# A change to a kernel

A Trainium2 kernel in raw Bass. Each change is traced through the code before it is run; then its result is given, and at the end why.

## The inputs

From the reference program:

~~~python
D_MODEL = 1024
BATCH = 1
SEQ = 512
DEPTH = 1
A_HEADS = 8
A_KV_HEADS = 2
A_HEAD_DIM = 64
WINDOW = 128
BLOCK = 128
N_BUCKETS = 32
MAX_DISTANCE = 128
B_HEADS = 4
B_KEY_DIM = 64
B_VAL_DIM = 128
B_RANK = 16
GATE_TAU = 16.0
CHUNK = 64
N_GROUPS = 4
EXPERTS_PER_GROUP = 8
TOP_K = 2
D_EXPERT = 256
EPS = 1e-6
NEG_INF = -1e30
IN_SPLITS = (
    A_HEADS * A_HEAD_DIM,
    A_KV_HEADS * A_HEAD_DIM,
    A_KV_HEADS * A_HEAD_DIM,
    B_HEADS * B_KEY_DIM,
    B_HEADS * B_KEY_DIM,
    B_HEADS * B_VAL_DIM,
    B_HEADS * B_VAL_DIM,
    B_RANK,
    D_MODEL,
    D_MODEL,
)
IN_WIDTH = sum(IN_SPLITS)
kernel_name = "hybrid_swa_gla_hier_moe_encoder"
_drawn_inputs = setup_inputs
def setup_inputs(seed: int = 0) -> dict:
    key = jax.random.key(seed)
    ks = jax.random.split(key, 22)
    f32 = jnp.float32
    def nrm(k, shape, scale):
        return jax.random.normal(k, shape, f32) * scale
    bk = B_HEADS * B_KEY_DIM
    return {
        "x": nrm(ks[0], (BATCH, SEQ, D_MODEL), 1.0),
        "w_in": nrm(ks[1], (DEPTH, D_MODEL, IN_WIDTH), D_MODEL ** -0.5),
        "rel_bias": nrm(ks[2], (N_BUCKETS, A_HEADS), 0.5),
        "attn_sink": nrm(ks[3], (DEPTH, A_HEADS), 0.5),
        "gla_wr_fwd": nrm(ks[4], (DEPTH, B_RANK, bk), B_RANK ** -0.5),
        "gla_br_fwd": nrm(ks[5], (DEPTH, bk), 0.1),
        "gla_wr_bwd": nrm(ks[6], (DEPTH, B_RANK, bk), B_RANK ** -0.5),
        "gla_br_bwd": nrm(ks[7], (DEPTH, bk), 0.1),
        "gla_norm": 1.0 + nrm(ks[8], (DEPTH, B_VAL_DIM), 0.01),
        "w_branch_a": nrm(ks[9], (DEPTH, A_HEADS * A_HEAD_DIM, D_MODEL), (A_HEADS * A_HEAD_DIM) ** -0.5),
        "w_branch_b": nrm(ks[10], (DEPTH, B_HEADS * B_VAL_DIM, D_MODEL), (B_HEADS * B_VAL_DIM) ** -0.5),
        "w_out": nrm(ks[11], (DEPTH, D_MODEL, D_MODEL), D_MODEL ** -0.5),
        "norm_mix": 1.0 + nrm(ks[12], (DEPTH, D_MODEL), 0.01),
        "norm_ffn": 1.0 + nrm(ks[13], (DEPTH, D_MODEL), 0.01),
        "router_group_w": nrm(ks[14], (DEPTH, D_MODEL, N_GROUPS), D_MODEL ** -0.5),
        "router_group_b": nrm(ks[15], (DEPTH, N_GROUPS), 0.01),
        "router_expert_w": nrm(ks[16], (DEPTH, D_MODEL, N_GROUPS * EXPERTS_PER_GROUP), D_MODEL ** -0.5),
        "router_expert_b": nrm(ks[17], (DEPTH, N_GROUPS * EXPERTS_PER_GROUP), 0.01),
        "expert_w_gate": nrm(ks[18], (DEPTH, N_GROUPS, EXPERTS_PER_GROUP, D_MODEL, D_EXPERT), D_MODEL ** -0.5),
        "expert_w_up": nrm(ks[19], (DEPTH, N_GROUPS, EXPERTS_PER_GROUP, D_MODEL, D_EXPERT), D_MODEL ** -0.5),
        "expert_w_down": nrm(ks[20], (DEPTH, N_GROUPS, EXPERTS_PER_GROUP, D_EXPERT, D_MODEL), D_EXPERT ** -0.5),
        "norm_final": 1.0 + nrm(ks[21], (D_MODEL,), 0.01),
    }
def setup_inputs(seed=0):
    import zlib
    import numpy as np
    out = dict(_drawn_inputs(seed))
    spreads = {}
    factors = {'attn_sink': 28.272,
     'gla_br_bwd': 2.861,
     'gla_norm': 17.917,
     'router_group_b': 44.267,
     'router_expert_b': 14.642,
     'norm_final': 30.056,
     'rel_bias': 2.855,
     'norm_ffn': 4.923}
    for name, (base, spread) in spreads.items():
        noise = np.random.default_rng([zlib.crc32(name.encode()), seed]).standard_normal(out[name].shape)
        drawn = base * np.exp(spread * noise) if base else spread * noise
        out[name] = __import__('jax').numpy.asarray(drawn.astype(out[name].dtype))
    for name, factor in factors.items():
        out[name] = (out[name] * factor).astype(out[name].dtype)
    return out
~~~

## The kernel

This version passes the check below. Parts that the changes do not touch are left out, as marked.

~~~python
import math
from contextlib import ExitStack
import numpy as np
import concourse.bass as bass
from concourse import mybir
F32 = mybir.dt.float32
F32R = mybir.dt.float32r
BF16 = mybir.dt.bfloat16
I32 = mybir.dt.int32
U32 = mybir.dt.uint32
ALU = mybir.AluOpType
ACT = mybir.ActivationFunctionType
AX = mybir.AxisListType.X
P = 128
SEQ = 512
D = 1024
NT = SEQ // P
KC = D // P
# ... lines 19 to 38 left out
GW = TOKW // NGRP
GATE_A, GATE_B = TOK0 + TOKW, TOK0 + TOKW + D
SLOTS = 64
PAIRS = EXPERTS // 2
LAST = PAIRS - 2
ROUNDS = SEQ // SLOTS
NOWHERE = 2 * SEQ * 2
_at = 0
CONST = {}
# ... lines 48 to 89 left out
def hybrid_encoder(nc, x, w_in, rel_bias, attn_sink, wr_f, br_f, wr_b, br_b, gla_norm, w_a, w_b, w_out,
# ... lines 91 to 96 left out
    with ctx:
# ... lines 98 to 101 left out
        def place_at(at, name, width, dt=F32):
            with ExitStack() as gap:
                if at:
                    gap.enter_context(nc.sbuf_tensor(f"below_{name}", [P, at], F32))
                return gap.enter_context(nc.sbuf_tensor(name, [P, width], dt))
# ... lines 107 to 111 left out
        K = {n: cst[:, a:b] for n, (a, b) in CONST.items()}
# ... lines 113 to 127 left out
        place = sb("place", [P, 2 * NT])
        by_pair = sb("by_pair", [P, 2 * NT, PAIRS], F32R)[:, :, :]
        pi = sb("pi", [P, 5, 2 * NT], I32)
        UNIT = float(2 ** 23)
        pf = sb("pf", [P, 2, 2 * NT])
        wts = sb("wts", [P, 2, NT])
        ztab, gtab = sb("ztab", [P, P], I32), sb("gtab", [P, P], I32)
# ... lines 135 to 167 left out
        JOBW = KC * GW
# ... lines 169 to 215 left out
        hnT = v3(place_at(0, "hnT", KC * 512), 512)
        TURNED = ((0, 1), (2, 3), (4, 5), (3, 5))
        hot = place_at(D, "hot", 2 * NT * P, F32R)[:, :].rearrange("p (k n) -> p k n", k=2 * NT)
        SMALL = XL
# ... lines 220 to 230 left out
        both_halves = place_at(YA + 2 * WSLOT + D + SEQ, "both_halves", NG + EXPERTS)
# ... lines 232 to 245 left out
        EXTRA = (7, 8, 9, 4, 5, 6)
# ... lines 247 to 259 left out
        assert all(arrived[LAST - 1, m_] == 128 for m_ in range(3)) and (LAST - 1) % 4 == 1
        xg_in, xg_extra, xg_last = (place_at(a_, n_, D)[:, :] for a_, n_ in
                                    ((XL + D, "xg"), (MG, "xg_extra"), (YA + WSLOT + (NT - 1) * 2 * D, "xg_last")))
# ... lines 263 to 268 stand in the diff
        gfin = place_at(YA + WSLOT + NT * 2 * D, "gfin", D)[:, :]
        junk3 = place_at(YA + WSLOT + NT * 2 * D + D, "squares3", D)
        ylast = [[place_at(MG + (2 * i_ + j_) * D, f"ylast{i_}{j_}", D, F32R)[:, :] for j_ in range(2)] for i_ in range(2)]
        spare = YA + WSLOT + NT * 2 * D + 2 * D
        owner = v3(place_at(spare, "owner", 2 * SEQ, F32R), SEQ)
        two_rows = place_at(spare + 2 * SEQ, "two_rows", P // 2)[:, :]
        assert spare + 2 * SEQ + P // 2 <= YA + 2 * WSLOT
# ... lines 276 to 280 left out
        TABLE, WEIGHTS = slice(256, 384), slice(384, 512)
        wtab = place_at(SMALL + 768 + 4 * NT, "slot_weights", P)[:, :]
        dealt = place_at(SMALL + 768 + 4 * NT, "dealt_slots", P)[:, :]
        lastw = place_at(SMALL + 768 + 4 * NT + P, "last_tokens", 3 + 2 * NT)
        tokf, rel4, wcol = lastw[:, 0:2], v3(lastw[:, 2:2 + 2 * NT], NT), lastw[:, 2 + 2 * NT:3 + 2 * NT]
        bank = [ctx.enter_context(nc.psum_tensor(f"bank{i}", [P, 512], F32)) for i in range(4)]
        mid_rows = ctx.enter_context(nc.psum_tensor("mid_rows", [P, D], F32))
# ... lines 288 to 293 left out
        names = """ident_in const_in norm_in onehot_in small_in rows_in0 rows_in1 rows_in2 rows_in3 v_out toep_in res_in gain_in
# ... lines 295 to 301 left out
            hT_done hnT_outA hnT_outD rl_done lt_out rl_out rexp_in rexp_done selb_done cb_done rank_done hot_done first_done cnt_done tabs_done act_done
# ... lines 303 to 328 left out
        def job_view(w, J):
            n = {"q": 256, "k": P, "tok": GW}[jobs[J][0]]
            at = (J % 2) * JOBW
# ... lines 332 to 362 left out
        def weights(n, m, e, a, b):
            at = ring[EXTRA[2 * m + e] if n is None else place_of[n, m, e]]
# ... lines 365 to 395 left out
        def _(sp):
# ... lines 397 to 413 left out
            def load_first(cs, sem):
                at = TOK0 + GW * jobs[0][1]
                sp.dma_start(raw1_view(cs.start // 4)[:, cs.start % 4:(cs.stop - 1) % 4 + 1, :],
                             w_rows[:, cs, at:at + GW]).then_inc(sem, 16)
            load_rows(0)
            sp.dma_start(K["ident"], c_mat[:, IDENT:IDENT + P]).then_inc(s["ident_in"], 16)
# ... lines 420 to 425 left out
            for k in range(2, 2 * len(jobs)):
# ... lines 427 to 441 left out
                else:
                    at = K0 if what[0] == "k" else TOK0 + GW * what[1]
                    n = P if what[0] == "k" else GW
                    sp.dma_start(dst, w_rows[:, cs, at:at + n]).then_inc(raw1_in[k % RAWS], 16)
            def load_unit(u):
# ... lines 447 to 450 left out
                if kind == "gate":
                    at = (GATE_A, GATE_B)[side] + P * j
                    sp.dma_start(dst.rearrange("p (c n) -> p c n", c=KC), w_rows[:, :, at:at + P]).then_inc(to, 16)
# ... lines 454 to 522 left out
            sp.wait_ge(s["rl_done"], 4)
            load_part(21)
            sp.wait_ge(s["rl_done"], 6)
# ... lines 526 to 531 stand in the diff
            load_part(22)
            def used(m, n):
                sp.wait_ge(s[("g_done", "u2_done", "dn_done")[m]], (n + 2, n + 1, 2 * (n + 1))[m])
# ... lines 535 to 575 left out
        def _(pool):
# ... lines 577 to 580 left out
            def inverse_root(dst, sums, n):
                nc.gpsimd.tensor_scalar(dst, sums, 1.0 / n, EPS, ALU.mult, ALU.add).then_inc(s["mean_done"], 1)
# ... lines 583 to 613 left out
            pool.wait_ge(s["hT_done"], 2 * NT)
            nc.gpsimd.memset(xg_in, 0.0).then_inc(s["zeroed"], 1)
            pool.wait_ge(s["zeroed"], 8)
            def gather(t, n, k, prev, to=None):
# ... lines 618 to 624 stand in the diff
                                        bounds_check=SEQ - 1, oob_is_err=False).then_inc(s[f"gathered{k}"], 16)
            def scatter(t, n, k):
                pool.wait_ge(s["y_outA"], n + 2)
                nc.gpsimd.tensor_copy(zcol[:, k:k + 1], ztab[:, bass.ds(t, 1)]).then_inc(s["zcol_done"], 1)
                pool.wait_ge(s["y_outD"], n + 2)
                pool.sem_inc(s["pool_step"], 1)
                pool.wait_ge(s["zcol_done"], n + 1)
                pool.sem_inc(s["pool_step"], 1)
                pool.indirect_dma_start(out=z_dram, out_offset=bass.IndirectOffsetOnAxis(ap=zcol[:, k:k + 1], axis=0),
                                        in_=y_sb, in_offset=None,
                                        bounds_check=2 * SEQ - 1, oob_is_err=False).then_inc(s[f"scattered{k}"], 16)
            def first_gather(k):
                pool.indirect_dma_start(out=xg[k], out_offset=None, in_=hn_dram,
                                        in_offset=bass.IndirectOffsetOnAxis(ap=gtab[:, k:k + 1], axis=0),
# ... lines 639 to 645 stand in the diff
                    gather(n + 2, n + 2, n % 2, True)
                else:
                    pool.wait_ge(s["dn_done"], 2 * (LAST - 1))
# ... lines 649 to 655 left out
            with pool.If(again > 0):
                pool.wait_ge(s["tabs_done"], 3)
                pool.sem_inc(s["pool_step"], 1)
                done = pool.alloc_register("pool_pairs_done")
                pool.reg_mov(done, 0)
                with pool.Fori(0, ROUNDS - 1) as r:
                    with pool.Fori(0, PAIRS) as j:
                        act_ = pool.value_load(acti[0:1, bass.ds(PAIRS * r + j, 1)], min_val=0, max_val=1)
                        with pool.If(act_ > 0):
                            dv = pool.snap(done, min_val=0, max_val=P)
                            n = LAST + dv
                            pool.wait_ge(s["xt_done"], 2 * n)
                            pool.sem_inc(s["pool_step"], 1)
# ... lines 669 to 671 left out
                            pool.sem_inc(s["pool_step"], 1)
                            pool.reg_add(done, done, 1)
            pool.sem_inc(s["moe_done"], 1)
# ... lines 675 to 678 left out
        def _(pe):
            mm = nc.tensor.matmul
            def tr(out_, in_):
                n = in_.shape[0]
                return nc.tensor.transpose(out_, in_, K["ident"][0:n, 0:n])
# ... lines 684 to 689 left out
            def turn_x(t):
                pe.wait_ge(s["xn_done"], t + 1)
                if t == NT - 1:
                    pe.wait_ge(s["xl_done"], 2)
                for c in range(KC):
                    if t == 2 and c == 4:
                        pe.wait_ge(s["gcol_done"], 1)
                    ins = tr(bank[XB[t][c // 4]][:, (c % 4) * P:(c % 4 + 1) * P], x_in[:, t, c * P:(c + 1) * P])
                    if c % 4 == 3:
                        ins.then_inc(s["xT_done"], 1)
# ... lines 700 to 707 left out
            tr(bank[KC - 1][:, 0:KC], g8).then_inc(s["gc_done"], 1)
# ... lines 709 to 757 left out
            mm(bank[5][0:HEADS, :], relb, onehot, start=True, stop=True).then_inc(s["v_done"], 1)
# ... lines 759 to 772 left out
            def logits(i):
# ... lines 774 to 784 left out
                qs, ks = slice(b * P, (b + 1) * P), slice(kb[0] * P, (kb[-1] + 1) * P)
                mm(out_, q2[:, h, qs], kh[:, kv, ks], start=True, stop=False)
                mm(out_, q2[:, h, qs], kl[:, kv, ks], start=False, stop=True).then_inc(s["lg_done"], 1)
# ... lines 788 to 852 left out
            def low_rank(b):
# ... lines 854 to 857 left out
                mm(bank[ZB[b]][:, :], rT[0:96, b * P:(b + 1) * P], wr3[0:96, :], start=True, stop=True).then_inc(s["z_done"], 1)
            def whole_decay(b):
                pe.wait_ge(s["la_done"], NT + 2)
                for h in range(GH):
                    at = (h * NT + b) * 2
# ... lines 863 to 907 left out
            def outputs(b):
# ... lines 909 to 916 left out
                for h in range(GH):
# ... lines 918 to 920 left out
                    ins = mm(o[:, cols], qdT[:, h, b * P:(b + 1) * P], st[:, b, cols], start=False, stop=True,
                             skip_group_check=True)
# ... lines 923 to 953 left out
            def keep_busy(n):
                for _ in range(n):
                    mm(bank[0][:, :], onesb[:, :], cst[:, IDENT:IDENT + 256].bitcast(BF16), start=True, stop=True, skip_group_check=True)
            def project(k, c):
                ts, ns = slice((k // 2) * P, (k // 2 + 1) * P), slice((k % 2) * 512, (k % 2 + 1) * 512)
# ... lines 959 to 976 left out
                project(k, KC - 2)
                project(k, KC - 1).then_inc(s["wo_done"], 1)
# ... lines 979 to 992 stand in the diff
                    ins = mm(bank[LT_BANK[t0]][at:at + NG + EXPERTS, ts], rw[:, c, :], hnT[:, c, ts],
                             start=(c < 2), stop=(c >= KC - 2), skip_group_check=True)
                ins.then_inc(s["rl_done"], 1)
            def token_major(t0, t1, n):
# ... lines 997 to 999 left out
                for t in range(t0, t1):
                    ins = mm(bank[1 if t < 2 else 3][:, t * (NG + EXPERTS):(t + 1) * (NG + EXPERTS)], turned_lg[0:BOTH, t * P:(t + 1) * P],
# ... lines 1002 to 1013 left out
            mm(bank[5][:, 0:NT * EXPERTS], onesb[0:1, :], pair_base.unsqueeze(1).to_broadcast([1, NT, EXPERTS]),
               start=True, stop=False, skip_group_check=True)
            mm(bank[5][:, 0:NT * EXPERTS], onesb[0:1, :], unit_base[:, 0:1].to_broadcast([1, NT * EXPERTS]),
               start=False, stop=False, skip_group_check=True)
            keep_busy(22)
            pe.wait_ge(s["selb_done"], 1)
            for t in range(NT):
                for u in range(t + 1):
                    ins = mm(bank[5][:, t * EXPERTS:(t + 1) * EXPERTS], (beforeb if u == t else onesb)[:, :], selb[:, u, :],
                             start=False, stop=(u == t), skip_group_check=True)
            ins.then_inc(s["rank_done"], 1)
            for u in range(NT):
# ... lines 1026 to 1057 stand in the diff
                for c in range(KC):
                    ins = tr(bank[c // 4][:, (c % 4) * P:(c % 4 + 1) * P], xv[:, c, :])
                    if c % 4 == 3:
                        ins.then_inc(s["xt_done"], 1)
# ... lines 1062 to 1071 stand in the diff
                    if c == KC - 1 or (halved and c == KC // 2 - 1):
                        ins.then_inc(s[("g_done", "u2_done")[m]], 1)
            def turn_h(n):
                pe.wait_ge(s["h_done"], n + 1)
                hv = h_sb.rearrange("p (q j) -> p j q", j=2)
                for j in range(2):
                    ins = tr(bank[3][:, j * P:(j + 1) * P], hv[:, j, :])
                ins.then_inc(s["ht_done"], 1)
            def down(n, own, k, loads):
# ... lines 1081 to 1084 left out
                for f in range(2):
                    for j in range(2):
                        for e in range(2):
                            ins = mm(bank[4 + f][e * SLOTS:(e + 1) * SLOTS, :], hT[:, j, e * SLOTS:(e + 1) * SLOTS],
                                     down_rows(own, e, j, f), start=(j == 0), stop=(j == 1), skip_group_check=True)
# ... lines 1090 to 1096 stand in the diff
                if n + 1 < LAST:
                    turn_x(n + 1, (n + 1) % 2, (n + 1) // 2 + 1)
                turn_h(n)
# ... lines 1100 to 1106 left out
            with pe.If(again > 0):
# ... lines 1108 to 1110 left out
                with pe.Fori(0, ROUNDS - 1) as r:
                    with pe.Fori(0, PAIRS) as j:
                        act_ = pe.value_load(acti[0:1, bass.ds(PAIRS * r + j, 1)], min_val=0, max_val=1)
                        with pe.If(act_ > 0):
                            dv = pe.snap(done, min_val=0, max_val=P)
                            n = LAST + dv
                            turn_x(n, 2, dv + 1)
# ... lines 1118 to 1122 left out
            def last_turn(i):
                k = (LAST + i) % 2
                pe.wait_ge(s[f"gathered{k}"], 16 * ((LAST + i) // 2 + 1))
                xv = (xg_in, xg_last)[i].rearrange("p (q c) -> p c q", c=KC)
                for c in range(KC):
                    ins = tr(bank[c // 4][:, (c % 4) * P:(c % 4 + 1) * P], xv[:, c, :])
# ... lines 1129 to 1210 left out
        def _(act):
# ... lines 1212 to 1222 left out
            def first_high(q):
                act.wait_ge((raw1_in[0], raw1_in[1], None, s["second_in"])[q], 16)
                raw, h, _ = first_piece(q)
                A(h, raw, ACT.Copy).then_inc(s["hi_done"], 1)
# ... lines 1227 to 1232 left out
            def split_high(k):
                J = k // 2
# ... lines 1235 to 1242 left out
            def queries(g):
                for v in range(2):
                    rows = slice(v * DH, (v + 1) * DH)
                    A(q2[rows, v * GRP + g, :], bank[g][rows, :], ACT.Copy, scale=DH ** -0.5).then_inc(s["q_hi"], 1)
            def tok_evac(n):
                g, t = TOK_ORDER[n // NT], n % NT
                act.wait_ge(s["tokp_done"], n + 1)
                A(tok[:, t, g * GW:(g + 1) * GW], bank[5 + n % 2][:, 0:GW], ACT.Copy).then_inc(s["tok_out"], 1)
            squares_x(0)
            act.wait_ge(s["gc_done"], 1)
            A(gcol[:], bank[KC - 1][:, 0:KC], ACT.Copy).then_inc(s["gcol_done"], 1)
# ... lines 1254 to 1277 left out
            for v in range(2):
                for o in (v, 1 - v):
                    A(kh[o * DH:(o + 1) * DH, v, :], bank[4][v * DH:(v + 1) * DH, :], ACT.Copy).then_inc(s["k_hi"], 1)
# ... lines 1281 to 1302 left out
            def pT_evac(i):
# ... lines 1304 to 1307 left out
                A(pT[:, i // GRP % 2, 0:nk, (i % GRP) * P:(i % GRP + 1) * P],
                  bank[2 + i % 2][:, 0:nk * P].rearrange("p (k n) -> p k n", k=nk), ACT.Copy).then_inc(s["ptT_out"], 1)
# ... lines 1310 to 1313 left out
            def split_high2(u):
# ... lines 1315 to 1317 left out
                A(wh2[:, u % 2, :], raw2[:, u % 2, :], ACT.Copy).then_inc(s["hi_done"], 1)
# ... lines 1319 to 1324 left out
            def rT_evac():
                act.wait_ge(s["rt_done"], 1)
                act.wait_ge(s["zeroed"], 5)
                for at in (0, 64):
                    A(rT[at:at + RANK, :], bank[0][0:RANK, :], ACT.Copy).then_inc(s["lr_hi"], 1)
            def wr_high():
                act.wait_ge(s["zeroed"], 2)
                for at in (0, 32):
                    A(wr3[at:at + RANK + 1, :], wr, ACT.Copy).then_inc(s["lr_hi"], 1)
# ... lines 1334 to 1375 left out
            def qk_evac(b):
# ... lines 1377 to 1382 left out
                A(kiT[:, b % 2, :], bank[TB[1]][:, :], ACT.Copy).then_inc(s["kt_out"], 1)
# ... lines 1384 to 1397 left out
            def merged_high(j):
# ... lines 1399 to 1401 left out
                A(mgh[:, j, :], mg[:, j, :], ACT.Copy).then_inc(s["mh_done"], 1)
# ... lines 1403 to 1435 left out
            def turned_rows(t):
                act.wait_ge(s["hT_done"], 2 * t + 1)
                A(hnT[:, 0:4, t * P:(t + 1) * P], bank[TURNED[t][0]][:, :].rearrange("p (c n) -> p c n", c=4), ACT.Copy
                  ).then_inc(s["hnT_outA"], 1)
            def turned_logits(t0, t1, routed):
                act.wait_ge(s["rl_done"], routed)
                A(turned_lg[0:BOTH, t0 * P:t1 * P], bank[LT_BANK[t0]][0:BOTH, t0 * P:t1 * P], ACT.Copy).then_inc(s["lt_out"], 1)
            for t in range(3):
                row_squares(t)
# ... lines 1445 to 1450 stand in the diff
            turned_logits(2, 3, 3)
            turned_logits(3, 4, 4)
            act.wait_ge(s["rexp_in"], 1)
# ... lines 1454 to 1459 stand in the diff
            def silu(n):
                act.wait_ge(s["u2_done"], n + 1)
                A(h_silu, bank[2][:, 0:FE], ACT.Silu).then_inc(s["silu2_done"], 1)
            def y_evac(n, k, waits, weight):
# ... lines 1464 to 1466 left out
                A(y_sb[:, 0:512], bank[4][:, :], ACT.Copy, scale=weight).then_inc(s["y_outA"], 1)
            def act_body(n, k, waits, following=True):
                silu(n)
                if following:
                    x_evac(n + 1)
                if n == 0:
                    act.wait_ge(s["ws_out"], 1)
# ... lines 1474 to 1480 stand in the diff
            again = act.value_load(acti[0:1, (ROUNDS - 1) * PAIRS:(ROUNDS - 1) * PAIRS + 1], min_val=0, max_val=1)
            with act.If(again > 0):
                done = act.alloc_register("act_pairs_done")
                act.reg_mov(done, 0)
                with act.Fori(0, ROUNDS - 1) as r:
                    with act.Fori(0, PAIRS) as j:
                        act_ = act.value_load(acti[0:1, bass.ds(PAIRS * r + j, 1)], min_val=0, max_val=1)
                        with act.If(act_ > 0):
                            dv = act.snap(done, min_val=0, max_val=P)
                            n = LAST + dv
                            x_evac(n)
# ... lines 1492 to 1495 left out
            def last_x(i):
                act.wait_ge(s["lx_done"], 2 * i + 1)
                A(xgT[:, 0:4, :], bank[0][:, :].rearrange("p (c n) -> p c n", c=4), ACT.Copy).then_inc(s["lx_out"], 1)
# ... lines 1499 to 1501 left out
            def last_high(i):
                for f in range(2):
                    act.wait_ge(s["ldn_done"], 2 * i + f + 1)
                    A(ylast[i][0][:, f * 512:(f + 1) * 512], bank[4 + f][:, :], ACT.Copy, scale=wtab[:, LAST + i:LAST + i + 1]
# ... lines 1506 to 1513 left out
            for f in range(2):
                act.wait_ge(s["ly_lo"], 2 + f + 1)
                A(mid_rows[:, f * 512:(f + 1) * 512], x2[:, 2, f * 512:(f + 1) * 512], ACT.Copy).then_inc(s["mid_in"], 1)
            for t in range(NT):
# ... lines 1518 to 1524 left out
                A(rstd3[:, t:t + 1], ss3[:, t:t + 1], ACT.Copy, scale=1.0 / D, bias=EPS).then_inc(s["ssA_done"], 1)
        @block.vector
        def _(dve):
# ... lines 1528 to 1533 left out
            def link(ins):
                dve.wait_ge(s["dve_step"], step(ins))
            def bc(ap, n):
                return ap.unsqueeze(len(ap.shape)).to_broadcast(list(ap.shape) + [n])
# ... lines 1538 to 1587 left out
            V.tensor_tensor(vrow, bank[5][0:HEADS, :], maskrow, ALU.add).then_inc(s["vrow_done"], 1)
# ... lines 1589 to 1603 left out
            V.tensor_copy(beforeb[:], K["before"]).then_inc(s["cb_done"], 1)
            V.tensor_copy(onesb[:], K["ones"]).then_inc(s["cb_done"], 1)
            V.tensor_copy(pair_base, K["e512"][0:1, :]).then_inc(s["cb_done"], 1)
            V.memset(unit_base, UNIT).then_inc(s["cb_done"], 1)
            queries(2)
            queries(3)
            def maxima(i):
                b, h = items[i]
                kb = key_blocks(b)
                n, at = P * len(kb), P * (kb[0] - b + 1)
# ... lines 1614 to 1621 left out
                V.tensor_tensor_reduce(s_sb[:, i % 2, 0:n], bank[i % 2][:, 0:n], bias[:, h, band], 1.0,
                                       sink[:, h:h + 1], ALU.add, ALU.max, mx[:, i % 2:i % 2 + 1]).then_inc(s["mx_done"], 1)
# ... lines 1624 to 1721 left out
            def state_backward(n):
# ... lines 1723 to 1728 left out
                if n == 1:
                    dve.sem_inc(s["st_done"], 1)
# ... lines 1731 to 1752 left out
            def merge(side, jj):
# ... lines 1754 to 1759 left out
                if side == 1:
                    for j in (2 * jj, 2 * jj + 1):
                        dve.wait_ge(s["mul_done"], KC + j + 1)
                        V.tensor_tensor(mg[:, j, :], mg[:, j, :], sigB[j % 2][:, :], ALU.add).then_inc(s["merged"], 1)
# ... lines 1764 to 1800 left out
            def residual(t):
                if t == 0:
                    dve.wait_ge(s["res_in"], 16 * NT)
                for n in range(2):
                    k = 2 * t + n
                    dve.wait_ge(s["wo_done"], k + 1)
                    cols = slice(n * 512, (n + 1) * 512)
                    V.tensor_tensor(x2[:, t, cols] if t < NT - 1 else bank[k][:, :], x2[:, t, cols], bank[k][:, :], ALU.add
# ... lines 1809 to 1815 left out
            def router_in(t):
                dve.wait_ge(s["hT_done"], 2 * t + 2)
                V.tensor_copy(hnT[:, 4:8, t * P:(t + 1) * P], bank[TURNED[t][1]][:, :].rearrange("p (c n) -> p c n", c=4)
                              ).then_inc(s["hnT_outD"], 1)
            def router_out(t0, t1, turned):
                dve.wait_ge(s["rl_done"], turned)
                V.tensor_tensor(lg[:, t0:t1, :], bank[1 + t0][:, t0 * (NG + EXPERTS):t1 * (NG + EXPERTS)].rearrange(
                    "p (t n) -> p t n", n=NG + EXPERTS), rb[:].unsqueeze(1).to_broadcast([P, t1 - t0, NG + EXPERTS]), ALU.add
# ... lines 1824 to 1826 left out
            normed(0)
            residual(2)
            normed(1)
# ... lines 1830 to 1836 stand in the diff
            router_out(0, 2, 2)
            router_out(2, 4, 6)
# ... lines 1839 to 1847 left out
            keys4 = K["key4"].unsqueeze(1).to_broadcast([P, NT, NG])
            keys8 = K["key8"].unsqueeze(1).unsqueeze(1).to_broadcast([P, NT, NG, NE])
# ... lines 1850 to 1854 left out
            g_ = step(V.tensor_tensor(g_hot, g_lg, bc(gmax, NG), ALU.is_equal))
            after(e_)
            e_ = step(V.tensor_tensor(one1, e_lg, bc(v1, NE), ALU.is_equal))
# ... lines 1858 to 1866 left out
            g_ = step(V.tensor_tensor(g_hot, g_hot, bc(gkey, NG), ALU.is_equal))
            after(e_)
            e_ = step(V.tensor_tensor(one1, one1, bc(ekey, NE), ALU.is_equal))
            V.tensor_tensor(shifted, g_lg, bc(gmax, NG), ALU.subtract).then_inc(s["rexp_in"], 1)
            after(e_)
            e_ = step(V.scalar_tensor_tensor(out=second, in0=one1, scalar=-3e38, in1=e_lg, op0=ALU.mult, op1=ALU.add))
            after(e_)
            e_ = step(V.tensor_reduce(v2, second, AX, ALU.max))
            step(V.tensor_tensor(one1, one1, bc(g_hot, NE), ALU.mult))
            after(e_)
            e_ = step(V.tensor_tensor(one2, second, bc(v2, NE), ALU.is_equal))
# ... lines 1878 to 1885 left out
            V.tensor_reduce(ex, gap, AX, ALU.add).then_inc(s["rexp_in"], 1)
            after(e_)
# ... lines 1888 to 1904 stand in the diff
            u_ = step(V.tensor_tensor(pi[:, 1, :], pi[:, 1, :], pi[:, 4, :], ALU.bitwise_xor))
            after(l_)
            l_ = step(V.tensor_tensor(by_pair, K["iota"][:, 0:PAIRS].unsqueeze(1).to_broadcast([P, 2 * NT, PAIRS]),
# ... lines 1908 to 1913 stand in the diff
            after(u_)
            for w in range(2):
# ... lines 1916 to 1924 stand in the diff
                              K["iota"].rearrange("p (x l e) -> p x e l", l=4, e=8)).then_inc(s["tabs_done"], 1)
                dve.wait_ge(s["tabs_done"], 1)
                for w in range(2):
                    ks = slice(w * NT, (w + 1) * NT)
                    V.tensor_tensor(hot2[:, ks, :], dealt2.unsqueeze(1).to_broadcast([P, NT, P]), bc(pf[:, 0, ks], P),
                                    ALU.is_equal).then_inc(s["hot_done"], NT)
# ... lines 1931 to 1937 stand in the diff
                for k in range(2 * NT):
                    V.tensor_scalar(weights_at[:, k, :], K["iota"], pf[:, 1, k:k + 1],
                                    wts[:, k // NT, k % NT:k % NT + 1], ALU.is_equal, ALU.mult).then_inc(s["hot_done"], 1)
# ... lines 1941 to 1946 stand in the diff
            def hidden(n):
                dve.wait_ge(s["silu2_done"], n + 1)
# ... lines 1949 to 1957 left out
            def dve_body(n, k, waits, following=True):
                hidden(n)
                if following:
                    x_evac(n + 1)
                h_evac(n)
                if n == 0:
                    dve.wait_ge(s["ws_done"], 1)
                    V.tensor_copy(wtab[:, 0:PAIRS], bank[3][:, WEIGHTS][:, 0:PAIRS]).then_inc(s["ws_out"], 1)
# ... lines 1966 to 1972 stand in the diff
            link(V.tensor_scalar(w1, ex, 1.0, None, ALU.add))
            link(V.tensor_tensor(w1, w1, gsum, ALU.mult))
            link(V.reciprocal(wts[:, 0, :], w1))
            link(V.tensor_tensor(wts[:, 1, :], wts[:, 0, :], ex, ALU.mult))
            link(V.tensor_tensor(by_weight, K["iota"][:, 0:PAIRS].unsqueeze(1).to_broadcast([P, 2 * NT, PAIRS]),
                                      bc(pf[:, 1, :], PAIRS), ALU.is_equal))
            V.tensor_tensor(by_weight, by_weight, bc(wts[:].rearrange("p w t -> p (w t)"), PAIRS), ALU.mult).then_inc(s["hot_done"], 1)
            dve.wait_ge(s["cnt_done"], 1)
            link(V.tensor_copy(cnt[:, 0:EXPERTS], bank[4][0:1, P:P + EXPERTS]))
            evenodd = cnt[:, 0:EXPERTS].rearrange("p (j e) -> p e j", e=2)
            link(V.tensor_tensor(cnt[:, EXPERTS:], evenodd[:, 0, :], evenodd[:, 1, :], ALU.max))
            nr = (ROUNDS - 1) * PAIRS
            link(V.tensor_tensor(actf[:, 0:nr].rearrange("p (r j) -> p r j", j=PAIRS),
                                 cnt[:, EXPERTS:].unsqueeze(1).to_broadcast([1, ROUNDS - 1, PAIRS]),
                                 K["thr"][0:1, :].rearrange("p (r j) -> p r j", j=PAIRS), ALU.is_gt))
            link(V.tensor_reduce(actf[:, nr:nr + 1], actf[:, 0:nr], AX, ALU.max))
# ... lines 1989 to 1992 left out
            with dve.If(again > 0):
# ... lines 1994 to 1996 left out
                with dve.Fori(0, ROUNDS - 1) as r:
                    with dve.Fori(0, PAIRS) as j:
                        act_ = dve.value_load(acti[0:1, bass.ds(PAIRS * r + j, 1)], min_val=0, max_val=1)
                        with dve.If(act_ > 0):
                            dv = dve.snap(done, min_val=0, max_val=P)
                            n = LAST + dv
                            x_evac(n)
# ... lines 2004 to 2009 left out
            def last_x(i):
                dve.wait_ge(s["lx_done"], 2 * i + 2)
                V.tensor_copy(xgT[:, 4:8, :], bank[1][:, :].rearrange("p (c n) -> p c n", c=4)).then_inc(s["lx_out"], 1)
            def last_owner(i):
                for tt in range(NT):
                    V.tensor_scalar(owner[:, i, tt * P:(tt + 1) * P], K["iota"], rel4[:, i, tt:tt + 1], None, ALU.is_equal
                                    ).then_inc(s["ltab_done"], 1)
# ... lines 2017 to 2027 left out
            def accumulate(n, t, f, at):
                cols = slice(f * 512, (f + 1) * 512)
                dve.wait_ge(s["comb_done"], n)
                V.tensor_tensor(x2[:, t, cols], x2[:, t, cols], bank[at][:, :], ALU.add).then_inc(s["f_acc"], 1)
# ... lines 2032 to 2037 left out
            V.tensor_reduce(two_rows, K["ident"].rearrange("p (c w) -> p c w", w=2), AX, ALU.add).then_inc(s["ltab_done"], 1)
# ... lines 2039 to 2095 left out
~~~

## The check

Each version is built for the chip and then run in the instruction-level simulator with its race detector on. The run must end, and the outputs must be finite and agree with the reference within bounds. A version can fail by a data race, a semaphore race, a deadlock, NaN or inf, wrong values, a read of memory that it has not written, or a refusal by the build. The simulator fills memory that was never written with NaN and refuses most reads of bytes that still belong to an earlier tile. The race detector takes semaphore waits and drains, with what follows from them, as order. Queue order serves between TensorE's matmuls and transposes, except in the row-tile case below; on another engine it does not order a compute instruction's write after an earlier compute instruction's read, whatever the distance. It also counts as data races, when nothing orders them, two engines on one PSUM bank and 32-partition quadrant, reads included; two matmuls from different row tiles of one tiling mode into one bank and quadrant; and two Pool instructions in which different Q7 cores both read or both write the same 16 partitions, the cores being counted from each operand's start partition. A wait on an engine's compute instruction covers its earlier compute instructions. Most reads of SBUF or PSUM bytes last written under another tensor's name are refused, padding included.

## Change 1, to the kernel above

~~~diff
--- before.py
+++ after.py
@@ -263,6 +263,7 @@
         xg = [xg_in, xg_in, xg_extra]
         xgT = v3(place_at(0, "xgT", D), P)
         y_sb = place_at(D, "y", D)[:, :]
+        first_slots = place_at(0, "first_slots", P)[:, :]
         h_silu, h_sb = place_at(SMALL, "h_silu", FE)[:, :], place_at(SMALL + FE, "h_sb", FE)[:, :]
         hT = v3(place_at(SMALL + 2 * FE, "hT", 2 * P), P)
         zt = place_at(YA + WSLOT, "zt", NT * 2 * D)[:, :].rearrange("p (t w n) -> p t w n", t=NT, w=2)
@@ -526,6 +527,7 @@
             load_part(19)
             sp.wait_ge(s["hn_out"], 16 * (ZERO_PIECES + NT))
             sp.wait_ge(s["hT_done"], 2 * NT)
+            sp.wait_ge(s["pool_step"], 1)
             load_part(20)
             sp.wait_ge(s["x2_done"], 2 * NT)
             sp.wait_ge(s["gathered0"], 16)
@@ -618,7 +620,7 @@
                 if prev:
                     pool.wait_ge(s["xt_done"], 2 * n)
                 nc.gpsimd.tensor_copy(gcolm[:, k:k + 1], gtab[:, bass.ds(t, 1)]).then_inc(s["gcolm_done"], 1)
-                pool.wait_ge(s["gcolm_done"], n)
+                pool.wait_ge(s["gcolm_done"], n + 1)
                 pool.sem_inc(s["pool_step"], 1)
                 pool.indirect_dma_start(out=xg[k] if to is None else to, out_offset=None, in_=hn_dram,
                                         in_offset=bass.IndirectOffsetOnAxis(ap=gcolm[:, k:k + 1], axis=0),
@@ -639,7 +641,9 @@
                                         bounds_check=SEQ - 1, oob_is_err=False).then_inc(s[f"gathered{k}"], 16)
             pool.wait_ge(s["gcolm_done"], 1)
             first_gather(0)
+            pool.sem_inc(s["pool_step"], 1)
             pool.wait_ge(s["xt_done"], 2)
+            pool.wait_ge(s["gcolm_done"], 2)
             first_gather(1)
             for n in range(LAST):
                 if n + 2 < PAIRS - 1:
@@ -979,14 +983,16 @@
             def turn_hn(t):
                 pe.wait_ge(s["hn_done"], t + 1)
                 for c in range(KC):
-                    if t == NT - 1 and c % 4 == 0:
-                        pe.wait_ge(s["hnT_outD"], 2 + c // 4)
+                    if t == NT - 1 and c == 0:
+                        pe.wait_ge(s["hnT_outA"], 3)
+                    if t == NT - 1 and c == 4:
+                        pe.wait_ge(s["hnT_outD"], 2)
                     ins = tr(bank[TURNED[t][c // 4]][:, (c % 4) * P:(c % 4 + 1) * P], hn_st[:, t, c * P:(c + 1) * P])
                     if c % 4 == 3:
                         ins.then_inc(s["hT_done"], 1)
             def route(t0, t1):
-                pe.wait_ge(s["hnT_outA"], t1)
-                pe.wait_ge(s["hnT_outD"], t1)
+                pe.wait_ge(s["hnT_outA"], t1 + 1)
+                pe.wait_ge(s["hnT_outD"], t1 - 1)
                 ts = slice(t0 * P, t1 * P)
                 for c in range(KC):
                     at = (c % 2) * HALF
@@ -1026,32 +1032,48 @@
                 ins = mm(bank[4][0:1, P:P + EXPERTS], onesb[:, 0:1], selb[:, u, :], start=(u == 0), stop=(u == NT - 1),
                          skip_group_check=True)
             ins.then_inc(s["cnt_done"], 1)
-            keep_busy(11)
+            keep_busy(6)
             pe.wait_ge(s["rl_out"], 2)
             for k in range(2 * NT):
                 pe.wait_ge(s["hot_done"], k + 1)
+                ins = mm(bank[3][:, TABLE][:, 0:1], hot[:, k, :].bitcast(F32), by_pair[:, k, 0:1].bitcast(F32), start=(k == 0),
+                         stop=(k == 2 * NT - 1), skip_group_check=True)
+            ins.then_inc(s["first_done"], 1)
+            keep_busy(8)
+            for k in range(2 * NT):
+                pe.wait_ge(s["hot_done"], 2 * NT + k + 1)
                 ins = mm(bank[3][:, TABLE][:, 0:PAIRS], hot[:, k, :], by_pair[:, k, :], start=(k == 0), stop=(k == 2 * NT - 1),
                          skip_group_check=True)
             ins.then_inc(s["first_done"], 1)
-            keep_busy(17)
+            keep_busy(5)
             def slot_weights():
                 pe.wait_ge(s["hTs_done"], 1)
-                pe.wait_ge(s["hot_done"], 2 * NT + 1)
+                pe.wait_ge(s["hot_done"], 4 * NT + 1)
                 for k in range(2 * NT):
                     ins_ = mm(bank[3][:, WEIGHTS][:, 0:PAIRS], hot[:, k, :].bitcast(F32), by_weight[:, k, :], start=(k == 0),
                               stop=(k == 2 * NT - 1), skip_group_check=True)
                 ins_.then_inc(s["ws_done"], 1)
             def later_tables():
-                pe.wait_ge(s["hot_done"], 6 * NT + 1)
+                pe.wait_ge(s["hot_done"], 8 * NT + 1)
                 for k in range(2 * NT):
                     ins_ = mm(bank[3][:, TABLE], hot2[:, k, :], tokens_at[:, k, :], start=(k == 0), stop=(k == 2 * NT - 1),
                               skip_group_check=True)
                 ins_.then_inc(s["first_done"], 1)
-                pe.wait_ge(s["hot_done"], 8 * NT + 1)
+                pe.wait_ge(s["hot_done"], 10 * NT + 1)
                 for k in range(2 * NT):
                     ins_ = mm(bank[3][:, WEIGHTS], hot2[:, k, :].bitcast(F32), weights_at[:, k, :], start=(k == 0),
                               stop=(k == 2 * NT - 1), skip_group_check=True)
                 ins_.then_inc(s["ws_done"], 1)
+            def turn_first():
+                pe.wait_ge(s["gathered0"], 16)
+                xv = xg[0].rearrange("p (q c) -> p c q", c=KC)
+                for c in range(KC):
+                    at = bank[(0, 1, 5, 4)[c // 2]][:, (c % 2 + (2 if c >= 6 else 0)) * P:]
+                    ins = tr(at[:, 0:P], xv[:, c, :])
+                    if c == 1:
+                        ins.then_inc(s["first_done"], 1)
+                    if c % 4 == 3:
+                        ins.then_inc(s["xt_done"], 1)
             def turn_x(n, k, loads):
                 pe.wait_ge(s[f"gathered{k}"], 16 * loads)
                 xv = xg[k].rearrange("p (q c) -> p c q", c=KC)
@@ -1062,10 +1084,12 @@
             def gate_or_up(n, m, own, k, loads, halved=False):
                 pe.wait_ge(m_in[k][m], loads(m))
                 for c in range(KC):
-                    if m == 0 and c == 0:
-                        pe.wait_ge(s["xgt_outA"], n + 1)
-                    if m == 0 and c == KC // 2:
-                        pe.wait_ge(s["xgt_outD"], n + 1)
+                    if m == 0 and c % 2 == 0 and halved:
+                        pe.wait_ge(s[("xgt_outA", "xgt_outD")[c // 2 % 2]], c // 4 + 1)
+                    if m == 0 and c == 0 and not halved:
+                        pe.wait_ge(s["xgt_outA"], n + 2)
+                    if m == 0 and c == KC // 2 and not halved:
+                        pe.wait_ge(s["xgt_outD"], n + 2)
                     for e in range(2):
                         ins = mm(bank[2][e * SLOTS:(e + 1) * SLOTS, m * FE:(m + 1) * FE], xgT[:, c, e * SLOTS:(e + 1) * SLOTS],
                                  weights(own, m, e, c * FE, (c + 1) * FE), start=(c == 0), stop=(c == KC - 1), skip_group_check=True)
@@ -1090,7 +1114,7 @@
                     ins.then_inc(s["dn_done"], 1)
             def weights_of(n):
                 return n, n % 4, lambda m: arrived[n, m]
-            turn_x(0, 0, 1)
+            turn_first()
             gate_or_up(0, 0, *weights_of(0), halved=True)
             for n in range(LAST):
                 gate_or_up(n, 1, *weights_of(n))
@@ -1445,6 +1469,8 @@
             turned_rows(0)
             row_squares(3)
             turned_rows(1)
+            act.wait_ge(s["hT_done"], 4)
+            A(hnT[:, 4:8, P:2 * P], bank[TURNED[1][1]][:, :].rearrange("p (c n) -> p c n", c=4), ACT.Copy).then_inc(s["hnT_outA"], 1)
             turned_rows(2)
             turned_logits(0, 2, 1)
             turned_rows(3)
@@ -1454,6 +1480,11 @@
             A(group_exp, group_exp, ACT.Exp).then_inc(s["rexp_done"], 1)
             act.wait_ge(s["rexp_in"], 2)
             A(rs[:, 6, :], rs[:, 6, :], ACT.Exp).then_inc(s["rexp_done"], 1)
+            def first_x():
+                act.wait_ge(s["first_done"], 3)
+                A(xgT[:, 0:2, :], bank[0][:, 0:2 * P].rearrange("p (c n) -> p c n", c=2), ACT.Copy).then_inc(s["xgt_outA"], 1)
+                act.wait_ge(s["xt_done"], 2)
+                A(xgT[:, 4:6, :], bank[5][:, 0:2 * P].rearrange("p (c n) -> p c n", c=2), ACT.Copy).then_inc(s["xgt_outA"], 1)
             def x_evac(n):
                 act.wait_ge(s["xt_done"], 2 * n + 1)
                 A(xgT[:, 0:4, :], bank[0][:, :].rearrange("p (c n) -> p c n", c=4), ACT.Copy).then_inc(s["xgt_outA"], 1)
@@ -1474,7 +1505,7 @@
                 y_evac(n, k, waits, wtab[:, n:n + 1])
             act.wait_ge(s["first_done"], 1)
             act.sem_inc(s["y_outA"], 1)
-            x_evac(0)
+            first_x()
             for n in range(LAST):
                 act_body(n, (n + 1) % 2, (n + 1) // 2 if n >= 1 else None, following=(n < LAST - 1))
             act.wait_ge(s["act_done"], 1)
@@ -1830,7 +1861,6 @@
             residual(3)
             normed(2)
             router_in(0)
-            router_in(1)
             normed(3)
             router_in(2)
             router_in(3)
@@ -1888,17 +1918,27 @@
             link(V.tensor_tensor(one2, one2, bc(ekey, NE), ALU.is_equal))
             link(V.tensor_tensor(one2, one2, bc(g_hot, NE), ALU.mult))
             V.tensor_tensor(selb[:], sel[:, 0], sel[:, 1], ALU.add).then_inc(s["selb_done"], 1)
-            V.tensor_copy(dealt.rearrange("p (x e l) -> p x e l", l=4, e=8),
-                          K["iota"].rearrange("p (x l e) -> p x e l", l=4, e=8))
+            for e in range(2):
+                V.tensor_scalar(first_slots[:, e * SLOTS:(e + 1) * SLOTS].rearrange("p (x e l) -> p x e l", l=4, e=8),
+                                K["iota"][:, e * SLOTS:(e + 1) * SLOTS].rearrange("p (x l e) -> p x e l", l=4, e=8),
+                                UNIT + e * (SEQ - SLOTS), None, ALU.add)
+            V.tensor_copy(by_pair[:, :, 0:1], K["tokval"].unsqueeze(2))
             dve.wait_ge(s["rank_done"], 1)
             link(V.tensor_tensor(sel[:], sel[:], bank[5][:, 0:NT * EXPERTS].rearrange("p (t e) -> p t e", t=NT).unsqueeze(1)
                                  .to_broadcast([P, 2, NT, EXPERTS]), ALU.mult))
             link(V.tensor_reduce(place[:].rearrange("p (k t) -> p k t", k=2), sel[:], AX, ALU.add))
+            for w in range(2):
+                ks = slice(w * NT, (w + 1) * NT)
+                V.tensor_tensor(hot[:, ks, :], first_slots.unsqueeze(1).to_broadcast([P, NT, P]), bc(place[:, ks], P),
+                                ALU.is_equal).then_inc(s["hot_done"], NT)
             number = place[:].bitcast(I32)
             V.tensor_scalar(pi[:, 2, :], number, 3, SLOTS, ALU.logical_shift_right, ALU.bitwise_and)
             V.tensor_scalar(pi[:, 4, :], number, 10, PAIRS - 1, ALU.logical_shift_right, ALU.bitwise_and)
             V.tensor_scalar(pi[:, 1, :], number, SLOTS - 1, None, ALU.bitwise_and)
             link(V.tensor_scalar(pi[:, 3, :], number, 2, (ROUNDS - 1) * PAIRS, ALU.logical_shift_right, ALU.bitwise_and))
+            dve.wait_ge(s["first_done"], 1)
+            link(V.tensor_scalar(ztab[:, 0:1], bank[3][:, TABLE][:, 0:1], float(NOWHERE), None, ALU.add))
+            V.tensor_scalar(gtab[:, 0:1], ztab[:, 0:1], 1, None, ALU.logical_shift_right).then_inc(s["gcolm_done"], 1)
             u_ = step(V.tensor_tensor(pi[:, 1, :], pi[:, 1, :], pi[:, 2, :], ALU.bitwise_or))
             l_ = step(V.tensor_tensor(pf[:, 1, :], pi[:, 3, :], pi[:, 4, :], ALU.add))
             after(u_)
@@ -1908,6 +1948,8 @@
                                       bc(pf[:, 1, :], PAIRS), ALU.is_equal))
             after(u_)
             u_ = step(V.tensor_copy(pf[:, 0, :], pi[:, 1, :]))
+            link(V.tensor_copy(dealt.rearrange("p (x e l) -> p x e l", l=4, e=8),
+                               K["iota"].rearrange("p (x l e) -> p x e l", l=4, e=8)))
             dve.wait_ge(s["wo_done"], 2 * NT)
             after(l_)
             V.tensor_tensor(by_pair, by_pair, bc(K["tokval"], PAIRS), ALU.mult)
@@ -1916,9 +1958,9 @@
                 ks = slice(w * NT, (w + 1) * NT)
                 V.tensor_tensor(hot[:, ks, :], dealt.unsqueeze(1).to_broadcast([P, NT, P]), bc(pf[:, 0, ks], P),
                                 ALU.is_equal).then_inc(s["hot_done"], NT)
-            dve.wait_ge(s["first_done"], 1)
-            link(V.tensor_scalar(ztab[:, 0:PAIRS], bank[3][:, TABLE][:, 0:PAIRS], float(NOWHERE), None, ALU.add))
-            V.tensor_scalar(gtab[:, 0:PAIRS], ztab[:, 0:PAIRS], 1, None, ALU.logical_shift_right).then_inc(s["gcolm_done"], 1)
+            dve.wait_ge(s["first_done"], 2)
+            link(V.tensor_scalar(ztab[:, 1:PAIRS], bank[3][:, TABLE][:, 1:PAIRS], float(NOWHERE), None, ALU.add))
+            V.tensor_scalar(gtab[:, 1:PAIRS], ztab[:, 1:PAIRS], 1, None, ALU.logical_shift_right).then_inc(s["gcolm_done"], 1)
             def later_tables():
                 later = slice(PAIRS, P)
                 V.tensor_copy(dealt2.rearrange("p (x e l) -> p x e l", l=4, e=8),
@@ -1931,7 +1973,7 @@
                 for k in range(2 * NT):
                     V.tensor_scalar(tokens_at[:, k, :], K["iota"], pf[:, 1, k:k + 1], K["tokval"][:, k:k + 1],
                                     ALU.is_equal, ALU.mult).then_inc(s["hot_done"], 1)
-                dve.wait_ge(s["first_done"], 2)
+                dve.wait_ge(s["first_done"], 4)
                 V.tensor_scalar(ztab[:, later], bank[3][:, TABLE][:, later], float(NOWHERE), None, ALU.add).then_inc(s["tabs_done"], 1)
                 dve.wait_ge(s["tabs_done"], 2)
                 V.tensor_scalar(gtab[:, later], ztab[:, later], 1, None, ALU.logical_shift_right).then_inc(s["tabs_done"], 1)
@@ -1941,6 +1983,11 @@
                 dve.wait_ge(s["ws_done"], 2)
                 V.tensor_copy(wtab[:, later], bank[3][:, WEIGHTS][:, later]).then_inc(s["ws_out"], 1)
                 dve.wait_ge(s["ws_out"], 2)
+            def first_x():
+                dve.wait_ge(s["xt_done"], 1)
+                V.tensor_copy(xgT[:, 2:4, :], bank[1][:, 0:2 * P].rearrange("p (c n) -> p c n", c=2)).then_inc(s["xgt_outD"], 1)
+                dve.wait_ge(s["xt_done"], 2)
+                V.tensor_copy(xgT[:, 6:8, :], bank[4][:, 2 * P:].rearrange("p (c n) -> p c n", c=2)).then_inc(s["xgt_outD"], 1)
             def x_evac(n):
                 dve.wait_ge(s["xt_done"], 2 * n + 2)
                 V.tensor_copy(xgT[:, 4:8, :], bank[1][:, :].rearrange("p (c n) -> p c n", c=4)).then_inc(s["xgt_outD"], 1)
@@ -1966,7 +2013,7 @@
                     dve.wait_ge(s["ws_out"], 1)
                 y_evac(n, k, waits, wtab[:, n:n + 1])
             dve.sem_inc(s["y_outD"], 1)
-            x_evac(0)
+            first_x()
             dve.wait_ge(s["rexp_done"], 1)
             link(V.tensor_reduce(gsum, shifted, AX, ALU.add))
             dve.wait_ge(s["rexp_done"], 2)
~~~

### Trace

1. The diff in order.
 - `first_slots`: [P,128] at offset 0, under `hnT` and `xgT`.
 - SP: a `pool_step` ≥ 1 wait before `load_part(20)`.
 - Pool: `gather` waits `gcolm_done` n+1; a `pool_step` increment follows `first_gather(0)`; `gcolm_done` ≥ 2 comes before `first_gather(1)`.
 - PE router: `turn_hn(3)` and `route` use new `hnT_outA`/`hnT_outD` counts.
 - PE tables: a one-column table in bank 3 before the 16-column one; `hot_done` thresholds rise by 8; `turn_first` fills banks 0, 1, 5, 4; `xgt_out` counts shift by one.
 - ACT: evacuates tile 1's second half; `first_x`.
 - DVE: `router_in(1)` removed; first table's one-hots, split `ztab`/`gtab`, moved `dealt`, `first_done` ≥ 4, `first_x`.

2. `first_slots` bytes. Does offset 0 still hold live `hnT` data? DVE writes it after `router_out(2, 4, 6)`, which waits `rl_done` 6. All route matmuls precede that count, and their waits cover every `hnT` write. The DVE reads in the `hot` comparison follow two `link` waits, which cover the unlinked write. `xgT` overwrites the bytes only after PE's `first_done` or `xt_done`, which follow `hot_done`. Closed.

3. SP. Can `pool_step` ≥ 1 hang? The increment needs `gcolm_done` 1, so it needs router work. The printed code after `load_part(20)` already waits `gathered0` 16 before `load_part(22)`, so the first gather never depended on later loads. Part 20 alone moves behind it. `pool_step` is incremented by Pool alone in the printed lines; an earlier unseen increment would only let SP pass sooner. No cycle appears.

4. `gcolm_done`. DVE gives 1 (column 0) and 2 (columns 1 to 15). Pool has seen 2 before `first_gather(1)`. `gather` n=2 increments to 3 and waits 3; n=8 gives 9; n=14 gives 15. `first_gather(1)` also needs `xt_done` 2, given by `turn_first`, and DVE's second increment does not need `xt_done`. The two writers are ordered by Pool's own wait. Closed.

5. Router counts. ACT: tile 0 gives A=1, tile 1 gives 2, the new copy of bank `TURNED[1][1]`=3 gives 3, tile 2 gives 4, tile 3 gives 5. DVE: tiles 0, 2, 3 give D=1, 2, 3.
 - `turn_hn(3)`: c=0 overwrites bank 3, waits A≥3, the new copy. c=4 overwrites bank 5, waits D≥2, tile 2. Both right.
 - The `turned_logits` calls show routes (0,2), (2,3), (3,4). They wait A≥3,D≥1; A≥4,D≥2; A≥5,D≥3: exactly their tiles.
 - Cycle? The new copy needs only `hT_done` 4, from `turn_hn(1)`. `normed(3)` precedes `router_in(2)` as before, and `row_squares(3)` precedes the copy. None.

6. First table values. Is `place` compared in the right coding? `place` is UNIT + 512·expert + rank, since `number` is decoded with bit 9 as parity and bits 10 up as pair. `first_slots` holds, for e=0, UNIT+slot; for e=1, iota 64..127 plus UNIT+448, that is UNIT+512+slot. It therefore picks pair 0, rank below 64, exactly the pair 0 and round 0 entry. All values are integers below 2^24, exact in fp32. The (x e l) from (x l e) permutation has blocks of 32, so splitting at 64 gives the same order as `dealt`. Unused slots sum to 0, become 2048 in `ztab` and 1024 in `gtab`, beyond `bounds_check`. The `by_pair` column 0 is `tokval`, shape [P,8,1] both sides.

7. First table ordering. `by_pair` and `hot` are written by DVE before `hot_done` 4 and 8; PE waits 1..8. DVE overwrites `by_pair` and `hot` only after `first_done` ≥ 1, so the write-after-read is ordered. DVE reads column 0 of the table in bank 3 inside a `link` before `hot_done` 12 and 16, while PE's second table waits from 9. No bank 3 overlap; `keep_busy` goes to bank 0. `hot` at D..2D lies over `hnT`; step 2's `rl_done` closes that, and the later `wo_done` wait was already met in `residual(3)` with k+1=8.

8. `hot_done` totals: 8 first, 16 second, 17 after `by_weight` (4NT+1), 25 after `hot2`, 33 after `tokens_at` (8NT+1), 41 (10NT+1). All agree. `first_done`: 1, 2, 3 at `turn_first` c=1, 4 in `later_tables`. ACT's 3 and DVE's 4 agree.

9. `turn_first` banks. c=0,1 bank 0; c=2,3 bank 1; c=4,5 bank 5 columns 0..255; c=6,7 bank 4 columns 256..511. ACT reads bank 0 after c=1, DVE bank 1 after c=3, ACT bank 5 and DVE bank 4 after c=7. PE writes no bank being read. Bank 5's rank was read before `hot_done`. Bank 4 still holds counts at columns 128..159: are they lost? The Trainium skill's PSUM page says a start flag clears bits over the zero region, not data, so the unwritten columns stay readable. DVE reads `cnt` after its own `xt_done` 2 wait, and before `hidden(0)`, on which `turn_h` and `down(0)` depend. No collision.

10. `xgT` handoff. The halved gate waits A≥1 (c=0), D≥1 (c=2), A≥2 (c=4), D≥2 (c=6), matching 0:2, 2:4, 4:6, 6:8. For n=1 the evacuation gives 3 = n+2; n=13 gives 15. `turn_x(1)` overwrites banks 0 and 1 after those waits. Its `xt_done` becomes 3 and 4, as `x_evac(1)` expects.

11. Moved pieces. `dealt` is written in a `link` before the second `hot`; its address rests on `XL`, set in unprinted lines, but its live range only shrinks. `pi` writes are still covered by the linked `pi[:, 3, :]`. Operands: `ztab` reads PSUM on DVE, PE reads matching F32 bitcasts, ACT reads PSUM. All legal. Any unprinted wait on the old `hnT_outD` or `gcolm_done` counts cannot be judged.

12. Weighing. The riskiest access is the `turn_first` write into bank 4 beside the unread counts, closed by DVE's `xt_done` 2 wait and the data-preserving start flag. Every shifted count agrees. The forecast is a pass, with the unprinted waits as remaining risk.

Verdict before the run: it passes the check (chance of passing: 83 in 100).

### Result

The version passed the check.

## Why change 1 passed

A near version failed with a data race:

~~~text
PsumBankConflict: PSUM bank conflict (core 0): Activation READ(mid_rows) and the earlier DVE READ(mid_rows) both use PSUM bank 5, partitions 0-31, and nothing orders them: the earlier instruction is DVE instruction #483 and engine Activation is only synchronized with DVE instructions through #479.
Prior Instruction I-5953 : DVE TensorCopy wait:S[xt_done]>=2 out=[dt.float32@xgT_set+768:[[1024, 128], [1, 256]]] in=[dt.float32@mid_rows_set+768:[[1024, 128], [1, 256]]]  update:S[xgt_outD]++1
[cut]
~~~

From that version to this one:

~~~diff
--- before.py
+++ after.py
@@ -1069,5 +1069,5 @@
                 xv = xg[0].rearrange("p (q c) -> p c q", c=KC)
                 for c in range(KC):
-                    at = bank[(0, 1, 5, 5)[c // 2]][:, (c % 2 + (2 if c >= 6 else 0)) * P:]
+                    at = bank[(0, 1, 5, 4)[c // 2]][:, (c % 2 + (2 if c >= 6 else 0)) * P:]
                     ins = tr(at[:, 0:P], xv[:, c, :])
                     if c == 1:
@@ -1988,5 +1988,5 @@
                 V.tensor_copy(xgT[:, 2:4, :], bank[1][:, 0:2 * P].rearrange("p (c n) -> p c n", c=2)).then_inc(s["xgt_outD"], 1)
                 dve.wait_ge(s["xt_done"], 2)
-                V.tensor_copy(xgT[:, 6:8, :], bank[5][:, 2 * P:].rearrange("p (c n) -> p c n", c=2)).then_inc(s["xgt_outD"], 1)
+                V.tensor_copy(xgT[:, 6:8, :], bank[4][:, 2 * P:].rearrange("p (c n) -> p c n", c=2)).then_inc(s["xgt_outD"], 1)
             def x_evac(n):
                 dve.wait_ge(s["xt_done"], 2 * n + 2)
~~~

The place most easily broken is the second half of pair 0's evacuation. ACT and DVE both start after `xt_done` 2, and nothing orders one behind the other. They therefore need different PSUM banks.

`bank[(0, 1, 5, 4)[c // 2]]` gives them that. ACT reads `bank[5][:, 0:2 * P]` and DVE reads `bank[4][:, 2 * P:]`. In the near version chunks 6 and 7 also went to bank 5, and DVE read `bank[5][:, 2 * P:]`. The message names that copy: it waits `S[xt_done]>=2` and reads `mid_rows_set+768`, which is 512 + 256, the upper half of the second bank of `mid_rows`. The Activation read is cut off; it is likely the `bank[5]` copy in ACT's `first_x`. Disjoint columns did not help.

The deciding rule is in the check's text and the message: two engines on one bank and quadrant, reads included, need an order. The Trainium skill's PSUM page agrees, having measured ScalarE and VectorE reads colliding on trn2 even at disjoint columns, so the near version would likely be harmed on a chip (not run).

Moving to bank 4 is safe beside the counts in columns 128 to 159: the turned chunks use columns 256 to 511, and DVE reads the counts only after its own `xt_done` 2 wait.

The trace in hindsight. The forecast was right. Step 9 decided it: it gives ACT bank 5 and DVE bank 4 after c=7, which is the split the near version lacked. It stops at "No collision" without saying that two unordered reads of one bank are themselves a fault, and step 12 names the counts in bank 4 as the riskiest place instead.

The recounted totals hold: `hot_done` 8, 16, 17, 25, 33, 41; `gcolm_done` 15 at n=14; `xgt_outA` 15 at n=13.

Step 5's route calls and step 2's `rl_done` 6 rest partly on left-out lines, as does step 9's place for `hidden(0)`. The pass settles step 11's doubt about unprinted waits on the paths that ran, in the simulator only.

To carry over. When an evacuation is split between ACT and DVE behind the same semaphore count and nothing orders one behind the other, check that the two read different PSUM banks or different 32-partition quadrants; disjoint columns of one bank and quadrant are not enough, even when both only read.
